# A change to a kernel

A Trainium2 kernel in Tile for eight cores. Each change is traced through the code before it is run; then its result is given, and at the end why.

## The inputs

From the reference program:

~~~python
D_MODEL = 1024
BATCH = 1
SEQ = 512
DEPTH = 1
DA_HEADS = 8
DA_DK = 64
DA_DV = 2 * DA_DK
Q_BLOCK = 128
ML_HEADS = 4
ML_DK = 128
ML_DV = 256
ML_CHUNK = 128
CONV_K = 4
PEER_HEADS = 8
PEER_TOPK = 16
N_KEYS = 128
N_EXPERTS = N_KEYS * N_KEYS
PEER_DKEY = 128
PEER_CHUNK = 128
DA_QK_W = DA_HEADS * 2 * DA_DK
DA_V_W = DA_HEADS * DA_DV
ML_QK_W = ML_HEADS * ML_DK
ML_V_W = ML_HEADS * ML_DV
IN_SIZES = (DA_QK_W, DA_QK_W, DA_V_W, ML_QK_W, ML_QK_W, ML_V_W, ML_V_W,
            ML_HEADS, ML_HEADS, D_MODEL, D_MODEL)
IN_W = sum(IN_SIZES)
ALPHA = (2 * DEPTH) ** 0.25
BETA = (8 * DEPTH) ** -0.25
LN_EPS = 1e-5
kernel_name = "hybrid_diffattn_mlstm_peer_deepnorm_adaln"
~~~

The reference program's inputs, by name, type and shape, before any split over the cores:

~~~text
x: bfloat16 [1, 512, 1024]
c: bfloat16 [1, 1024]
w_ada: bfloat16 [1, 1024, 6144]
b_ada: bfloat16 [1, 6144]
w_in: bfloat16 [1, 1024, 8200]
b_if: bfloat16 [1, 2, 4]
conv_w: bfloat16 [1, 4, 1024]
conv_b: bfloat16 [1, 1024]
da_lambda: bfloat16 [1, 4, 64]
da_subln_g: bfloat16 [1, 128]
ml_norm_g: bfloat16 [1, 1024]
w_br_attn: bfloat16 [1, 1024, 1024]
w_br_mlstm: bfloat16 [1, 1024, 1024]
w_out: bfloat16 [1, 1024, 1024]
ln1_g: bfloat16 [1, 1024]
ln1_b: bfloat16 [1, 1024]
peer_wq: bfloat16 [1, 1024, 1024]
peer_keys: bfloat16 [1, 2, 128, 64]
peer_u: bfloat16 [1, 16384, 1024]
peer_v: bfloat16 [1, 16384, 1024]
ln2_g: bfloat16 [1, 1024]
ln2_b: bfloat16 [1, 1024]
~~~

## The kernel

This version passes the check below. Parts that the changes do not touch are left out, as marked.

~~~python
import math
import numpy as np
import ml_dtypes
import concourse.bass as bass
from concourse import mybir
F32 = mybir.dt.float32
BF = mybir.dt.bfloat16
U32 = mybir.dt.uint32
A = mybir.ActivationFunctionType
O = mybir.AluOpType
X = mybir.AxisListType.X
DBG = None
WARM = 10
WARM2 = 9
U0 = 0
T = 512
D = 1024
G8 = [list(range(8))]
AX = ("core_a", "core_b", "hbm")
ALPHA = 2.0 ** 0.25
EPS = 1e-5
NEG = -1.0e30
OFF = dict(daq=0, dak=1024, dav=2048, mlq=3072, mlk=3584, mlv=4096, mlo=5120,
           mli=6144, mlf=6148, ga=6152, gm=7176)
def input_shard_spec():
    return {
        "peer_u": (None, AX, None),
        "peer_v": (None, AX, None),
    }
def _consts():
    i = np.arange(128)
    eye = np.eye(128, dtype=np.float32)
    mask_n = np.where(i[None, :] <= i[:, None], 0.0, NEG)
    mask_t = np.where(i[:, None] <= i[None, :], 0.0, NEG)
    j16 = np.broadcast_to(np.arange(16)[:, None], (16, 128)).reshape(1, 2048)
    cb = np.concatenate([eye, mask_n, mask_t], 1).astype(ml_dtypes.bfloat16)
    triu = (i[:, None] <= i[None, :]).astype(np.float32)
    pair = 0.5 * ((i[:, None] % 64) == (i[None, :] % 64)).astype(np.float32)
    quad = 0.25 * ((i[:, None] % 32) == (i[None, :] % 32)).astype(np.float32)
    cf = np.concatenate([eye, triu, pair, quad], 1).astype(np.float32)
    code = [j1 * 16 + j2 for j1, n in CAND for j2 in range(n)]
    ci = np.broadcast_to(np.concatenate([i, np.array(code)])[None, :], (128, 178)).astype(np.uint32)
    return cb, cf, np.ascontiguousarray(ci)
CAND = [(0, 16), (1, 8), (2, 5), (3, 4), (4, 3), (5, 2), (6, 2), (7, 2)] + [(j, 1) for j in range(8, 16)]
def kernel(tc, ins, outs):
    nc = tc.nc
    V, S, P, PE = nc.vector, nc.scalar, nc.gpsimd, nc.tensor
    out = outs[0]
    def dump(name, ap):
        if DBG is None:
            return
        t = nc.dram_tensor("dbg_" + name, list(ap.shape), ap.dtype)
        nc.sync.dma_start(t[tuple(slice(None) for _ in ap.shape)], ap)
        DBG["dbg_" + name] = 1
    cbn, cfn, cin = _consts()
# ... lines 56 to 61 left out
    ORD = mybir.DependencyInfo(mybir.DependencyClass.NoSync, mybir.DependencyReason.SCHED_ONLY)
    mm_i = [0]
    SYNC = mybir.DependencyInfo(mybir.DependencyClass.Sync, mybir.DependencyReason.DATA)
    bulk = []
    def load(dst, src, lag=4):
        d = nc.sync.dma_start(out=dst, in_=src)
        if len(bulk) >= lag:
            tc.add_manual_dep(d.ins, bulk[-lag].ins.name, SYNC, reason="bound the queue")
        bulk.append(d)
    def small(dst, src):
        return nc.sync.dma_start(out=dst, in_=src)
    def evac(dst, src):
        mm_i[0] += 1
        if mm_i[0] % 2:
            S.copy(dst, src)
        else:
            V.tensor_copy(dst, src)
    cur = {}
    def open_cc(dsts):
        cur["ctx"] = tc.collective(replica_groups=G8, shared_outs=dsts, sems=len(dsts))
        cur["cc"] = cur["ctx"].__enter__()
        cur["sems"] = list(cur["cc"].sems)
    def close_cc():
        cur["ctx"].__exit__(None, None, None)
    def gather(dst, src, pat="R p f -> S p R f"):
        cc, recv = cur["cc"], cur["sems"].pop(0)
        inc = cc.remote_dma_broadcast_einops(dst, src, remote_sem=recv, repeat=pat)
        cc.wait_inc(recv, inc, acquire=[dst])
    def a2a(dst, src, pat="R P S F -> S P R F"):
        cc, recv = cur["cc"], cur["sems"].pop(0)
        inc = cc.remote_dma_broadcast_einops(dst, src, remote_sem=recv, rearrange=pat)
        cc.wait_inc(recv, inc, acquire=[dst])
    with (
# ... lines 95 to 99 left out
        tc.tile_pool(name="drm", bufs=1, space=bass.MemoryType.DRAM) as drm,
    ):
        def mm_t(bf=False):
            return psm.tile([128, 1024], BF, name="mm") if bf else psm.tile([128, 512], F32, name="mm")
        def tr_t():
            return pst.tile([128, 1024], BF, name="tr")
        def sm_t():
            return pss.tile([128, 512], F32, name="sm")
        cb = kp.tile([128, 384], BF, name="cb")
        cf = kp.tile([128, 512], F32, name="cf")
        cint = kp.tile([128, 178], U32, name="cint")
        cvec = kp.tile([128, 8], BF, name="cvec")
        onesb = kp.tile([1, 512], BF, name="onesb")
        negb = kp.tile([1, 128], BF, name="negb")
        onesf = kp.tile([128, 128], F32, name="onesf")
        mhalf = kp.tile([128, 8], F32, name="mhalf")
# ... lines 116 to 119 left out
        ones2 = kp.tile([2, 1], BF, name="ones2")
# ... lines 121 to 123 left out
        eps2 = kp.tile([1, 2], F32, name="eps2")
# ... lines 125 to 130 left out
        xres = kp.tile([128, 2, 256], BF, name="xres")
        lnr = kp.tile([128, 2, 256], BF, name="lnr")
        lnq = kp.tile([128, 2, 256], BF, name="lnq")
        kn = kp.tile([128, 2, 64], BF, name="kn")
        uT = kp.tile([128, 4, 8, 512], BF, name="uT")
        def u_load(g, lag=2):
            d = nc.sync.dma_start_transpose(out=uT[:, g], in_=ins["peer_u"][0, g * 512:(g + 1) * 512, :])
            tc.add_manual_dep(d.ins, bulk[-lag].ins.name, SYNC, reason="bound the queue")
            bulk.append(d)
        def warm(n):
            wps = mm_t()
            for _ in range(n):
                PE.matmul(wps[:, 0:384], lhsT=ident, rhs=cb[:, 0:384], start=True, stop=True)
        def rsqrt(dst, src):
            P.tensor_tensor(dst, src, mhalf[0:src.shape[0], 0:src.shape[1]], op=O.pow)
        with tc.sbuf_pool(name="ph1", bufs=1) as p1, tc.sbuf_pool(name="ph1b", bufs=2) as p1b:
            wada_src = ins["w_ada"][0].rearrange("(p k) n -> p k n", p=128)
            xs = p1.tile([128, 4, D], BF, name="xs")
            def load_x(tb):
                nc.sync.dma_start(out=xs[:, tb], in_=ins["x"][0, tb * 128:(tb + 1) * 128, :])
# ... lines 151 to 154 left out
            wada1 = p1.tile([128, 8, 256], BF, name="wada1")
            nc.sync.dma_start(out=wada1[:], in_=wada_src[:, :, bass.ds(pid * 256, 256)])
            bada = p1.tile([6, 128], BF, name="bada")
# ... lines 158 to 160 left out
            wn_ = p1.tile([128, 2, D], BF, name="wn")
            wnb = p1.tile([128, 8, 2], BF, name="wnb")
            wn = wn_[:].rearrange("p a d -> p (a d)").rearrange("p (k c) -> p k c", k=8)
            wt = {}
            def load_w(nm, idx):
                wt[nm] = p1.tile([128, 8, 128], BF, name="w_" + nm)
                load(wt[nm][:], win[:, :, bass.ds(idx * 128 + OFF[nm], 128)], 3)
            with nc.allow_non_contiguous_dma(reason="gate columns"):
                load(wnb[:, :, 0:1], win[:, :, bass.ds(head + OFF["mli"], 1)], 2)
                load(wnb[:, :, 1:2], win[:, :, bass.ds(head + OFF["mlf"], 1)], 2)
            load_w("mlq", head)
            load_w("mlk", head)
            small(cf[:], cf_d[:, :])
            cwr = p1.tile([4, 256], BF, name="cwr")
            small(cwr[:, 0:128], ins["conv_w"][0, :, bass.ds(head * 128, 128)])
            small(cwr[:, 128:256], ins["conv_w"][0, :, bass.ds(head * 128 + 512, 128)])
            cbr = p1.tile([1, 256], BF, name="cbr")
            small(cbr[:, 0:128], ins["conv_b"][:, bass.ds(head * 128, 128)])
            small(cbr[:, 128:256], ins["conv_b"][:, bass.ds(head * 128 + 512, 128)])
            bif = p1.tile([128, 2], BF, name="bif")
# ... lines 181 to 186 left out
            lamt = p1.tile([128, 256], BF, name="lamt")
            small(lamt[:], ins["da_lambda"][0].rearrange("a b -> (a b)").partition_broadcast(128))
            grow = p1.tile([2, 128], BF, name="grow")
            small(grow[0:1, :], ins["ml_norm_g"][:, bass.ds(pid * 128, 128)])
            small(grow[1:2, :], ins["da_subln_g"][:, :])
            load_w("mlo", pid)
            cf32 = p1.tile([128, 8], F32, name="cf32")
            th = p1.tile([128, 8], F32, name="cth")
# ... lines 195 to 198 left out
            shl = p1.tile([128, 8, 2], BF, name="shl")
            V.tensor_copy(shl[:, :, 0], th[:])
            V.tensor_sub(shl[:, :, 1], th[:], shl[:, :, 0])
            mods = {nm: kp.tile([128, 8, nj], F32, name=nm) for nm, nj in [("mod1", 2), ("mod2", 4)]}
            yaall = kp.tile([128, 8, 64], BF, name="yaall")
            ymall = kp.tile([128, 8, 128], BF, name="ymall")
            gall = kp.tile([128, 8, 2, 64], BF, name="gall")
            gall_f = gall[:].rearrange("p r a t -> p r (a t)")
            open_cc([mods["mod1"][:]])
            def ada(w, nj, j0, nm, t=None):
                modp = (t or sm_t)()
                for j in range(nj):
                    for k in range(8):
                        PE.matmul(modp[:, 2 * j:2 * j + 2], lhsT=w[:, k, j * 128:(j + 1) * 128], rhs=shl[:, k, :],
                                  start=(k == 0), stop=(k == 7))
                PE.matmul(modp[:, 16:16 + nj], lhsT=bada[:], rhs=ident[0:6, j0:j0 + nj], start=True, stop=True)
                modc = p1.tile([128, nj], F32, name=nm + "c")
                mv = modp[:, 0:2 * nj].rearrange("p (j h) -> p j h", h=2)
                V.reduce_sum(modc[:], mv, axis=X)
                V.tensor_add(modc[:], modc[:], modp[:, 16:16 + nj])
                modall = mods[nm]
                gather(modall[:], modc[:])
                return modall[:].rearrange("p r j -> p (r j)")
            s_sched = tc.manual_schedule(engines={mybir.EngineType.PE, mybir.EngineType.Pool, mybir.EngineType.DVE})
            s_sched.__enter__()
            xh = xs
            sq3 = p1b.tile([128, D], BF, name="p0")
            ag4 = p1.tile([128, 4, 2], F32, name="ag4")
            rs4 = p1.tile([128, 4], F32, name="rs4")
            def x_stats(tb):
                if tb % 2 == 1:
                    acc3 = p1.tile([128, 2], F32, name=f"acc{tb}")
                    S.activation(sq3[:], xs[:, tb], A.Identity, accum_out=acc3[:, 0:1])
                    S.activation(sq3[:], xs[:, tb], A.Square, accum_out=acc3[:, 1:2])
                    V.tensor_scalar(ag4[:, tb], acc3[:], 1.0 / D, None, op0=O.mult)
                    V.scalar_tensor_tensor(ag4[:, tb, 1:2], ag4[:, tb, 0:1], ag4[:, tb, 0:1], ag4[:, tb, 1:2], op0=O.mult, op1=O.subtract, reverse1=True)
                else:
                    st = p1b.tile([128, 2, 6], F32, name="st")
# ... lines 237 to 241 left out
            def x_norm(tb):
                V.tensor_scalar(xh[:, tb], xs[:, tb], ag4[:, tb, 0:1], rs4[:, tb:tb + 1], op0=O.subtract, op1=O.mult)
            hT = p1.tile([128, 8, T], BF, name="hT")
# ... lines 245 to 248 left out
            def x_turn(tb):
                for k in range(8):
                    PE.transpose(tps[k // 2][:, (k % 2) * 512 + tb * 128:(k % 2) * 512 + (tb + 1) * 128],
                                 xh[:, tb, k * 128:(k + 1) * 128], ident)
# ... lines 253 to 266 left out
            sc1p = kp.tile([128, 8], F32, name="sc1p")
            V.tensor_scalar_add(sc1p[:], mod1[:, 8:16], 1.0)
            for k in range(8):
# ... lines 270 to 272 left out
                else:
                    hT_last = V.tensor_scalar(hT[:, k, :], src, sc1p[:, k:k + 1], mod1[:, k:k + 1], op0=O.mult, op1=O.add)
            s_sched.__exit__(None, None, None)
            def after_h(i):
                tc.add_manual_dep(i.ins, hT_last.ins.name, ORD, reason="vector order")
            wada2 = p1.tile([128, 8, 512], BF, name="xs")
            for hh in range(2):
                load(wada2[:, hh * 4:(hh + 1) * 4], wada_src[:, hh * 4:(hh + 1) * 4, bass.ds(pid * 512 + 2048, 512)])
            wg = p1.tile([128, 8, 256], BF, name="wg")
# ... lines 282 to 294 left out
            def load_d(nm, every=0):
                wD[nm] = w16p.tile([128, 8, D], BF, name="w16")
                src = ins[nm][0].rearrange("(k p) n -> p k n", p=128)
                for hh in range(8):
                    load(wD[nm][:, hh:hh + 1], src[:, hh:hh + 1])
                    if every and nm != "peer_wq" and len(smalls) > 8:
                        small(*smalls.pop(0))
            load_d("w_br_attn")
            load_d("w_br_mlstm", 1)
            load_d("w_out", 1)
            def zT(nm):
                ps = mm_t()
                for k in range(8):
                    PE.matmul(ps[:], lhsT=wt[nm][:, k, :], rhs=hT[:, k, :], start=(k == 0), stop=(k == 7))
                return ps
            z_sched = tc.manual_schedule(engines={mybir.EngineType.PE, mybir.EngineType.Pool})
            z_sched.__enter__()
            gif = p1.tile([128, 4, 2], F32, name="gif")
            gps = sm_t()
# ... lines 314 to 319 left out
            biff = p1.tile([128, 2], F32, name="biff")
# ... lines 321 to 323 left out
            ab = p1.tile([128, 4], F32, name="ab")
            V.scalar_tensor_tensor(ab[:], gf, -1.0, gf, op0=O.mult, op1=O.max)
            S.activation(ab[:], ab[:], A.Exp, scale=-1.0)
            S.activation(ab[:], ab[:], A.Ln, bias=1.0)
            lf = p1.tile([128, 4], F32, name="lf")
            V.scalar_tensor_tensor(lf[:], gf, 0.0, ab[:], op0=O.min, op1=O.subtract)
            ex = p1.tile([128, 4], F32, name="ex")
            V.memset(ex[:, 0:1], 0.0)
            V.tensor_tensor_scan(ex[:, 1:4], onesf[:, 0:3], lf[:, 0:3], 0.0, op0=O.mult, op1=O.add)
            qkT, pre_ = {}, {}
            for nm in ["mlq", "mlk"]:
                ps = mlq_ps if nm == "mlq" else zT(nm)
                pre = pre_[nm] = p1.tile([128, 515], BF, name="pre_" + nm)
                V.memset(pre[:, 0:3], 0.0)
                S.copy(pre[:, 3:515], ps[:])
            cw_ps = mm_t()
            for i in range(2):
                PE.matmul(cw_ps[:, i * 5:i * 5 + 4], lhsT=cwr[:, i * 128:(i + 1) * 128], rhs=ident[0:4, 0:4], start=True, stop=True)
                PE.matmul(cw_ps[:, i * 5 + 4:i * 5 + 5], lhsT=cbr[:, i * 128:(i + 1) * 128], rhs=ident[0:1, 0:1], start=True, stop=True)
            cwc = p1.tile([128, 10], F32, name="cwc")
            V.tensor_copy(cwc[:], cw_ps[:, 0:10])
            def conv(nm, ci):
                pre = pre_[nm]
                cv = p1.tile([128, 512], F32, name="cv") if ci else p1.tile([128, 512], F32, name="E0")
                c = lambda j: cwc[:, ci * 5 + j:ci * 5 + j + 1]
                if ci == 0:
                    V.tensor_scalar(cv[:], pre[:, 0:512], c(0), c(4), op0=O.mult, op1=O.add)
                    for j in range(1, 4):
                        V.scalar_tensor_tensor(cv[:], pre[:, j:j + 512], c(j), cv[:], op0=O.mult, op1=O.add)
                else:
                    P.tensor_scalar(cv[:], pre[:, 0:512], c(0), c(4), op0=O.mult, op1=O.add)
                    for j in range(1, 4):
                        cj = p1.tile([128, 512], F32, name="cj")
                        P.tensor_scalar_mul(cj[:], pre[:, j:j + 512], c(j))
                        P.tensor_tensor(cv[:], cv[:], cj[:], op=O.add)
                return cv
            def silu(nm, cv):
                tq = p1.tile([128, 512], F32, name="cj") if nm == "mlk" else p1b.tile([128, 512], F32, name="p1")
                S.activation(tq[:], cv[:], A.Tanh, scale=0.5)
                qkT[nm] = p1.tile([128, 512], BF, name="T_" + nm)
                V.scalar_tensor_tensor(qkT[nm][:], tq[:], 1.0, cv[:], op0=O.add, op1=O.mult)
            cvk = conv("mlk", 1)
            cvq = conv("mlq", 0)
            qT = p1.tile([128, 512], BF, name="qT")
            kT = p1.tile([128, 512], BF, name="kT")
            ps = zT("daq")
            S.mul(qT[:], ps[:], 0.125)
            ps = zT("dak")
            S.copy(kT[:], ps[:])
            cum = sm_t()
            PE.matmul(cum[:, 0:4], lhsT=triu, rhs=lf[:], start=True, stop=False)
            PE.matmul(cum[:, 0:4], lhsT=onesf[:], rhs=ex[:], start=False, stop=True)
            cc_ = p1.tile([128, 4], F32, name="cc_")
            V.tensor_sub(cc_[:], gi, cum[:, 0:4])
            bsb = p1.tile([128, 4], F32, name="bsb")
            V.tensor_sub(bsb[:], gi, cc_[:])
            yaT = p1.tile([128, 8, 64], BF, name="yaT")
            ymT = p1.tile([128, 8, 128], BF, name="ymT")
            P.memset(ymT[:, :, 64:128], 0.0)
            ssq = p1.tile([128, 8], F32, name="ssq")
            s0s = p1.tile([128, 4], F32, name="s0s")
            def scores(qb):
                n = 128 * (qb + 1)
                pr, sm1 = [], None
                for m in range(2):
                    sc = mm_t()
                    PE.matmul(sc[:, 0:n], lhsT=qT[m * 64:(m + 1) * 64, qb * 128:(qb + 1) * 128], rhs=kT[m * 64:(m + 1) * 64, 0:n], start=True, stop=False)
                    PE.matmul(sc[:, n - 128:n], lhsT=ident, rhs=maskN, start=False, stop=True)
                    mx = p1b.tile([128, 1], F32, name=f"mx{m}")
                    V.tensor_reduce(mx[:], sc[:, 0:n], axis=X, op=O.max, negate=True)
                    p = p1b.tile([128, 512], F32, name=f"p{m}")
                    if m == 0:
                        acc = s0s[:, qb:qb + 1]
                    else:
                        sm1 = p1b.tile([128, 1], F32, name="sm1")
                        acc = sm1[:]
                    S.activation(p[:, 0:n], sc[:, 0:n], A.Exp, bias=mx[:], accum_out=acc)
                    pr.append(p)
                return pr, sm1
            a_ins = {}
            def attend_a(qb, pr, sm1):
                n = 128 * (qb + 1)
                V.reciprocal(sm1[:], sm1[:])
                V.tensor_scalar(sm1[:], sm1[:], s0s[:, qb:qb + 1], nlam[:], op0=O.mult, op1=O.mult)
                a = p1b.tile([128, 512], BF, name="a")
                a_ins[qb] = V.scalar_tensor_tensor(a[:, 0:n], pr[1][:, 0:n], sm1[:], pr[0][:, 0:n], op0=O.mult, op1=O.add)
                return a
            def attend_t(qb, a):
                n = 128 * (qb + 1)
                tp = tr_t()
                for kb in range(qb + 1):
                    PE.transpose(tp[:, kb * 128:(kb + 1) * 128], a[:, kb * 128:(kb + 1) * 128], ident)
                aT = p1.tile([128, n], BF, name=f"aT{qb}")
                (S.copy if qb == 3 else V.tensor_copy)(aT[:, 0:n], tp[:, 0:n])
                return aT
            def attend_v(qb, aT):
                for kb in range(qb + 1):
                    PE.matmul(oda[:, qb * 128:(qb + 1) * 128], lhsT=aT[:, kb * 128:(kb + 1) * 128], rhs=vda[:, kb, :], start=(kb == 0), stop=(kb == qb))
            def attend_sq(qb):
                junk = p1b.tile([128, 128], BF, name="junk")
                S.activation(junk[:, 0:128], oda[:, qb * 128:(qb + 1) * 128], A.Square, accum_out=ssq[:, qb:qb + 1])
            vml = p1.tile([128, 4, 129], BF, name="vml")
            vda = p1.tile([128, 4, 128], BF, name="vda")
            V.memset(vml[:, :, 128:129], 1.0)
            def values(tb):
                ps = mm_t()
                for k in range(8):
                    PE.matmul(ps[:, 0:256], lhsT=hT[:, k, tb * 128:(tb + 1) * 128], rhs=wn[:, k, :], start=(k == 0), stop=(k == 7))
                ev = S.copy if tb < 2 else V.tensor_copy
                ev(vda[:, tb, :], ps[:, 128:256])
                ev(vml[:, tb, 0:128], ps[:, 0:128])
            chl = p1.tile([128, 2, 4], BF, name="chl")
            V.tensor_copy(chl[:, 0], cc_[:])
            chi = V.tensor_sub(chl[:, 1], cc_[:], chl[:, 0])
            crow = sm_t()
            for tb in range(4):
                for hl in range(2):
                    PE.matmul(crow[0:1, tb * 128:(tb + 1) * 128], lhsT=chl[:, hl, tb:tb + 1], rhs=ident, start=(hl == 0), stop=(hl == 1))
            lp = p1.tile([128, 2], F32, name="lp")
            ljunk = p1.tile([128, 2, 64], F32, name="ljunk")
            lam4 = lamt[:].rearrange("p (a m d) -> p a m d", a=2, m=2)
            lj = V.tensor_mul(ljunk[:], lam4[:, :, 0, :], lam4[:, :, 1, :])
            tc.add_manual_dep(lj.ins, chi.ins.name, ORD, reason="vector order")
            V.reduce_sum(lp[:], ljunk[:], axis=X)
            nlam = p1.tile([128, 1], F32, name="nlam")
            lpe = p1.tile([128, 2], F32, name="lpe")
            S.activation(lpe[:], lp[:], A.Exp)
            V.scalar_tensor_tensor(nlam[:], lpe[:, 1:2], -0.2, lpe[:, 0:1], op0=O.add, op1=O.subtract)
            st_, aa, aT = {}, {}, {}
            def score(qb):
                st_[qb] = scores(qb)
            def att(qb):
                aa[qb] = attend_a(qb, *st_[qb])
            def tra(qb):
                aT[qb] = attend_t(qb, aa[qb])
            score(3)
            Mr = p1.tile([1, 512], F32, name="Mr")
            V.tensor_tensor_scan(Mr[:], onesf[0:1, 0:1].to_broadcast([1, 512]), crow[0:1, :], 0.0, op0=O.mult, op1=O.max)
            Mhl = p1.tile([1, 2, 512], BF, name="Mhl")
            V.tensor_copy(Mhl[:, 0, :], Mr[:])
            V.tensor_sub(Mhl[:, 1, :], Mr[:], Mhl[:, 0, :])
            score(2)
            values(0)
            silu("mlq", cvq)
            att(3)
            values(1)
            ps = zT("mlo")
            to = p1.tile([128, 512], BF, name="to")
            sgo = p1.tile([128, 512], BF, name="sgo")
            S.activation(to[:], ps[:], A.Tanh, scale=0.5)
            tra(3)
            score(1)
            att(2)
            score(0)
            att(1)
            att(0)
            gates = p1.tile([128, 8, 2, 64], BF, name="gates")
            def gate_z(i):
                ps = mm_t()
                for k in range(8):
                    PE.matmul(ps[:], lhsT=wg[:, k, i * 128:(i + 1) * 128], rhs=hT[:, k, :], start=(k == 0), stop=(k == 7))
                S.activation(gates[:, :, i, :], ps[:].rearrange("p (s t) -> p s t", s=8), A.Tanh, scale=0.5)
            gate_z(0)
            silu("mlk", cvk)
            emp = sm_t()
            for tb in range(4):
                for hl in range(2):
                    PE.matmul(emp[:, tb:tb + 1], lhsT=Mhl[:, hl, tb * 128:(tb + 1) * 128], rhs=onesb[0:1, 0:1], start=(hl == 0), stop=(hl == 1))
            emt = p1.tile([128, 4], F32, name="emt")
            emi = V.tensor_add(emt[:], bsb[:], emp[:, 0:4])
            tc.add_manual_dep(emi.ins, a_ins[0].ins.name, ORD, reason="vector order")
            S.activation(emt[:], emt[:], A.Exp, scale=-1.0)
            bps = mm_t()
            for hl in range(2):
                PE.matmul(bps[:], lhsT=negb[:], rhs=Mhl[:, hl, :], start=(hl == 0), stop=(hl == 1))
            PT = p1.tile([128, 4, 512], BF, name="PT")
            Es = []
            for j in range(4):
                n = 512 - 128 * j
                E = p1.tile([128, n], F32, name=f"E{j}")
                S.activation(E[:], bps[:, j * 128:512], A.Exp, bias=cc_[:, j:j + 1])
                P.affine_select(out=E[:, 0:128], in_=E[:, 0:128], pattern=[[1, 128]], compare_op=O.is_ge, fill=0.0, base=0, channel_multiplier=-1)
                Es.append(E)
            tra(2)
            values(2)
            tra(1)
            values(3)
            tra(0)
            def pt_block(j):
                n = 512 - 128 * j
                sp = mm_t()
                PE.matmul(sp[:, 0:n], lhsT=qkT["mlk"][:, j * 128:(j + 1) * 128], rhs=qkT["mlq"][:, j * 128:512], start=True, stop=True)
                V.scalar_tensor_tensor(PT[:, j, j * 128:512], sp[:, 0:n], 0.25 * 128 ** -0.5, Es[j][:], op0=O.mult, op1=O.mult)
            pt_block(0)
            pt_block(1)
            gml = p1.tile([128, 2], F32, name="gml")
            gmp = emp
            PE.matmul(gmp[:, 8:10], lhsT=grow[:], rhs=ident[0:2, 0:2], start=True, stop=True)
            V.tensor_scalar_mul(gml[:, 0:1], gmp[:, 8:9], 0.5)
            V.tensor_scalar_mul(gml[:, 1:2], gmp[:, 9:10], 0.8)
            oda = sm_t()
            for qb in range(4):
                attend_v(qb, aT[qb])
            for qb in range(4):
                attend_sq(qb)
            sa = p1.tile([128, 4], F32, name="sa")
            V.scalar_tensor_tensor(s0s[:], s0s[:], EPS, s0s[:], op0=O.mult, op1=O.mult)
            V.scalar_tensor_tensor(sa[:], ssq[:, 0:4], 1.0 / 128, s0s[:], op0=O.mult, op1=O.add)
            rsqrt(sa[:], sa[:])
            pt_block(2)
            pt_block(3)
            gate_z(1)
            V.tensor_scalar(sgo[:], to[:], 1.0, gml[:, 0:1], op0=O.add, op1=O.mult)
            open_cc([yaall[:], ymall[:], gall_f, mods["mod2"][:]])
            nums, ybs = [], []
            nq = p1.tile([128, 4], F32, name="nq")
            def num(tb):
                nu = mm_t()
                for j in range(tb + 1):
                    PE.matmul(nu[:, 0:129], lhsT=PT[:, j, tb * 128:(tb + 1) * 128], rhs=vml[:, j, :], start=(j == 0), stop=(j == tb))
                nums.append(nu)
                junk = p1b.tile([128, 128], BF, name="junk")
                S.activation(junk[:, 0:128], nu[:, 0:128], A.Square, accum_out=ssq[:, 4 + tb:5 + tb])
                V.tensor_copy(nq[:, tb:tb + 1], nu[:, 128:129])
                yb = p1.tile([128, 128], BF, name=f"yb{tb}")
                V.tensor_copy(yb[:], nu[:, 0:128])
                ybs.append(yb)
            def den():
                V.scalar_tensor_tensor(nq[:], nq[:], -1.0, nq[:], op0=O.mult, op1=O.max)
                V.tensor_max(nq[:], nq[:], emt[:])
                V.scalar_tensor_tensor(nq[:], nq[:], 0.5 * EPS, nq[:], op0=O.mult, op1=O.mult)
                V.scalar_tensor_tensor(nq[:], ssq[:, 4:8], 1.0 / 256, nq[:], op0=O.mult, op1=O.add)
                V.tensor_copy(dhl[:, 0], nq[:])
                V.tensor_sub(dhl[:, 1], nq[:], dhl[:, 0])
            dhl = p1.tile([128, 2, 4], BF, name="dhl")
            tpm = tr_t()
            for tb in range(4):
                num(tb)
            den()
            warm(6)
            tp = tr_t()
            yan = p1.tile([128, 4, 128], BF, name="yan")
            V.tensor_tensor(yan[:], oda[:].rearrange("p (q d) -> p q d", q=4), sa[:].unsqueeze(2).to_broadcast([128, 4, 128]), op=O.mult)
            for qb in range(4):
                PE.transpose(tp[:, qb * 128:(qb + 1) * 128], yan[:, qb], ident)
            V.tensor_scalar_mul(yaT[:].rearrange("p s t -> p (s t)"), tp[:, 0:512], gml[:, 1:2])
            a2a(yaall[:], yaT[:])
            for tb in range(4):
                PE.transpose(tpm[:, tb * 128:(tb + 1) * 128], ybs[tb][:], ident)
            V.tensor_mul(ymT[:, :, 0:64], tpm[:, 0:512].rearrange("p (s t) -> p s t", s=8), sgo[:].rearrange("p (s t) -> p s t", s=8))
            dn = mm_t()
            for tb in range(4):
                PE.matmul(dn[0:2, tb * 128:(tb + 1) * 128], lhsT=dhl[:, :, tb], rhs=ident, start=True, stop=True)
            S.copy(ymT[0:2, :, 64:128], dn[0:2, :].rearrange("p (s t) -> p s t", s=8))
            a2a(ymall[:], ymT[:])
            a2a(gall_f, gates[:].rearrange("p s a t -> p s (a t)"))
            mod2 = ada(wada2, 4, 2, "mod2", mm_t)
            m2hl = kp.tile([128, 2, 32], BF, name="m2hl")
            rowsq = kp.tile([128, 3, 256], F32, name="rowsq")
            def mod_row(q):
                rp = mm_t()
                for j in range(2):
                    for hl in range(2):
                        for dq in range(4):
                            c = q * 8 + dq * 2 + j
                            PE.matmul(rp[dq * 32:(dq + 1) * 32, j * 128:(j + 1) * 128], lhsT=m2hl[:, hl, c:c + 1].to_broadcast([128, 32]), rhs=ident,
                                      start=(hl == 0), stop=(hl == 1), tile_position=(0, dq * 32))
                S.activation(rowsq[:, q, :], rp[:, 0:256], A.Identity, scale=(0.5 if q == 0 else 1.0), bias=(1.0 if q == 2 else 0.0))
            close_cc()
            ymv = ymall[:].rearrange("p (a b) c -> p a b c", b=2)
            load_d("peer_wq", 1)
            while smalls:
                small(*smalls.pop(0))
        with tc.sbuf_pool(name="ph2b", bufs=4, reuse_waits="tile") as p2b, tc.sbuf_pool(name="ph2", bufs=1, reuse_waits="tile") as p2:
            gate4 = gall[:].rearrange("p (a g) b t -> p a g b t", g=2)
            pa = mm_t()
            warm(9)
            for j in range(8):
                for r in range(8):
                    PE.matmul(pa[:, j * 64:(j + 1) * 64], lhsT=wD["w_br_attn"][:, r, j * 128:(j + 1) * 128], rhs=yaall[:, r, :], start=(r == 0), stop=(r == 7))
                if j == 3:
                    rp = sm_t()
                    for r in range(8):
                        PE.matmul(rp[r // 2 % 2 * 64:r // 2 % 2 * 64 + 64, r // 4:r // 4 + 1], lhsT=ymall[0:2, r, 64:128], rhs=ones2[:], start=(r % 2 == 0), stop=(r % 2 == 1))
                    rn = kp.tile([128, 2], F32, name="rn")
                    V.tensor_copy(rn[:], rp[:, 0:2])
                    rsqrt(rn[:], rn[:])
                    rhl = kp.tile([128, 2, 2], BF, name="rhl")
                    V.tensor_copy(rhl[:, 0], rn[:])
                    rhi = V.tensor_sub(rhl[:, 1], rn[:], rhl[:, 0])
            irep = p2.tile([128, 128, 16], BF, name="irep")
            P.iota(irep[:], pattern=[[1, 128], [0, 16]], base=0, channel_multiplier=0, allow_small_or_imprecise_dtypes=True)
            j16 = p2b.tile([128, 16, 128], BF, name="t4k")
            P.iota(j16[:], pattern=[[1, 16], [0, 128]], base=0, channel_multiplier=0, allow_small_or_imprecise_dtypes=True)
            warm(1)
            rb = mm_t()
            for h in range(4):
                for hl in range(2):
                    PE.matmul(rb[:, h * 64:(h + 1) * 64], lhsT=rhl[:, hl, h // 2:h // 2 + 1].to_broadcast([128, 128]), rhs=ident[:, h % 2 * 64:h % 2 * 64 + 64], start=(hl == 0), stop=(hl == 1))
            warm(5)
            ymn = kp.tile([128, 8, 64], BF, name="ymn")
            ymni = V.tensor_tensor(ymn[:].rearrange("p (a b) t -> p a b t", b=2), ymv[:, :, :, 0:64],
                            rb[:, 0:256].rearrange("p (a t) -> p a t", a=4).unsqueeze(2).to_broadcast([128, 4, 2, 64]), op=O.mult)
            m2i = V.tensor_copy(m2hl[:, 0], mod2)
            tc.add_manual_dep(m2i.ins, ymni.ins.name, ORD, reason="vector order")
            V.tensor_sub(m2hl[:, 1], mod2, m2hl[:, 0])
            ya_ = p2.tile([128, 8, 64], F32, name="ya_")
            yai = V.scalar_tensor_tensor(ya_[:].rearrange("p (a b) t -> p a b t", b=2), gate4[:, :, 0], 1.0, pa[:].rearrange("p (a b t) -> p a b t", a=4, b=2), op0=O.add, op1=O.mult)
            tc.add_manual_dep(yai.ins, ymni.ins.name, ORD, reason="vector order")
            ym_ = p2.tile([128, 8, 64], F32, name="ym_")
            yT = p2.tile([128, 8, 64], BF, name="yT")
            for jh in range(2):
                js = slice(jh * 4, jh * 4 + 4)
                pm = mm_t()
                for j in range(4):
                    for r in range(8):
                        PE.matmul(pm[:, j * 64:(j + 1) * 64], lhsT=wD["w_br_mlstm"][:, r, (jh * 4 + j) * 128:(jh * 4 + j + 1) * 128], rhs=ymn[:, r, :], start=(r == 0), stop=(r == 7))
                ymi = V.scalar_tensor_tensor(ym_[:, js].rearrange("p (a b) t -> p a b t", b=2), gate4[:, jh * 2:jh * 2 + 2, 1], 1.0, pm[:, 0:256].rearrange("p (a b t) -> p a b t", a=2, b=2), op0=O.add, op1=O.mult)
                if jh:
                    tc.add_manual_dep(ymi.ins, yti.ins.name, SYNC, reason="order")
                yti = V.tensor_add(yT[:, js], ya_[:, js], ym_[:, js])
            mod_row(0)
            po = [mm_t(), mm_t()]
            for h in range(2):
                for k in range(8):
                    for dq in range(4):
                        PE.matmul(po[h][dq * 32:(dq + 1) * 32, 0:256], lhsT=yT[:, k, h * 32:(h + 1) * 32], rhs=wD["w_out"][:, k, dq * 256:(dq + 1) * 256],
                                  start=(k == 0), stop=(k == 7), tile_position=(0, dq * 32))
            class LNorm:
                def __init__(self, nm, src, st=None):
                    self.nm, self.src = nm, src
                    if st is None:
                        st = p2.tile([128, 6], F32, name=nm + "st")[:]
                        V.bn_stats(st, src)
                    self.ag = p2.tile([128, 2], F32, name=nm + "ag")
                    V.bn_aggr(self.ag[:], st)
                    V.scalar_tensor_tensor(self.ag[:, 1:2], self.ag[:, 0:1], self.ag[:, 0:1], self.ag[:, 1:2], op0=O.mult, op1=O.add)
                def mix(self):
                    pp = self.pp = sm_t()
                    PE.matmul(pp[:, 0:2], lhsT=onesf[0:1, :], rhs=eps2[:], start=True, stop=False)
                    PE.matmul(pp[:, 0:2], lhsT=quadf, rhs=self.ag[:], start=False, stop=True)
                def apply(self, dst, g, b):
                    mu = p2.tile([128, 2], F32, name=self.nm + "mu")
                    V.tensor_copy(mu[:], self.pp[:, 0:2])
                    var = p2.tile([128, 1], F32, name=self.nm + "var")
                    V.scalar_tensor_tensor(var[:], mu[:, 0:1], mu[:, 0:1], mu[:, 1:2], op0=O.mult, op1=O.subtract, reverse1=True)
                    rsqrt(var[:], var[:])
                    sc = p2b.tile([128, 256], F32, name="scr")
                    V.scalar_tensor_tensor(sc[:], self.src, mu[:, 0:1], g, op0=O.subtract, op1=O.mult)
                    return V.scalar_tensor_tensor(dst, sc[:], var[:], b, op0=O.mult, op1=O.add)
            keysT = p2.tile([128, 128], BF, name="keysT")
            u1 = p2.tile([128, 2, 256], F32, name="u1")
            x1q = p2.tile([128, 2, 256], F32, name="x1q")
            h2 = p2.tile([128, 2, 256], BF, name="h2")
            h2T = p2.tile([128, 2, 8, 32], BF, name="h2T")
            h2t = p2.tile([128, 2, 8, 256], BF, name="h2all")
            h2v = h2t[:].rearrange("p h r (k t) -> p h r k t", k=8)
            def resid(h):
                V.tensor_mul(u1[:, h], po[h][:, 0:256], rowsq[:, 0, :])
                V.scalar_tensor_tensor(u1[:, h], xres[:, h], ALPHA, u1[:, h], op0=O.mult, op1=O.add)
                return LNorm(f"l1{h}", u1[:, h])
            l1, l2 = {}, {}
            l1[0] = resid(0)
            tp = tr_t()
            PE.transpose(tp[:, 0:128], kn[:].rearrange("n a d -> n (a d)"), ident)
            S.copy(keysT[:], tp[:, 0:128])
            mod_row(1)
            warm(2)
            l1[0].mix()
            l1[1] = resid(1)
            mod_row(2)
            warm(5)
            l1[0].apply(x1q[:, 0], lnr[:, 0, :], lnr[:, 1, :])
            l1[1].mix()
            warm(4)
            l2[0] = LNorm("l20", x1q[:, 0])
            l1[1].apply(x1q[:, 1], lnr[:, 0, :], lnr[:, 1, :])
            l2[0].mix()
            l2[1] = LNorm("l21", x1q[:, 1])
            gsend = [w16p.tile([128, 8, 16, 64], BF, name="w16")[:].rearrange("p s e t -> p (s e t)").rearrange("p (h s e t) -> p h s e t", h=2, s=8, e=16)][0]
            grecv = [w16p.tile([128, 8, 16, 64], BF, name="w16")[:].rearrange("p s e t -> p (s e t)").rearrange("p (h s e t) -> p h s e t", h=2, s=8, e=16)][0]
            def send_h2(h):
                tp = tr_t()
                for j in range(2):
                    PE.transpose(tp[:, j * 128:(j + 1) * 128], h2[:, h, j * 128:(j + 1) * 128], ident)
                S.copy(h2T[:, h].rearrange("p (q j) t -> p j q t", j=2), tp[:, 0:256].rearrange("p (j q t) -> p j q t", j=2, q=4))
                gather(h2t[:, h], h2T[:, h].rearrange("p k t -> p (k t)"))
            l2[0].apply(h2[:, 0], rowsq[:, 2, :], rowsq[:, 1, :])
# ... lines 712 to 726 left out
            qpT = p2.tile([128, 8, 64], BF, name="qpT")
            S.copy(qpT[:].rearrange("p h t -> p (h t)"), pq[:])
            actT = w16p.tile([128, 16, 512], BF, name="w16")
            act_first, act_ps = [], {}
            def act_block(e, h=None, mid=None):
                if h != 1:
                    act_ps[e] = mm_t()
                ps = act_ps[e][:].rearrange("p (r h t) -> p h r t", r=8, h=2)
                for kk in range(8):
                    w = uT[:, e // 4, kk, (e % 4) * 128:(e % 4 + 1) * 128]
                    if mid and kk == 6:
                        mid()
                    if h is None:
                        mm_ins = PE.matmul(ps, lhsT=w, rhs=h2v[:, :, :, kk, :], start=(kk == 0), stop=(kk == 7))
                    else:
                        mm_ins = PE.matmul(ps[:, h], lhsT=w, rhs=h2v[:, h, :, kk, :], start=(kk == 0), stop=(kk == 7))
                    if not act_first:
                        act_first.append(mm_ins.ins.name)
                if h != 0:
                    S.activation(actT[:, e, :], act_ps[e][:], A.Gelu)
            a_sched = tc.manual_schedule(engines={mybir.EngineType.Activation})
            a_sched.__enter__()
            act_block(0, 0)
            ss = p2.tile([128, 2, 4, 128], U32, name="ss")
            sv = p2.tile([128, 2, 4, 16], F32, name="sv")
# ... lines 752 to 767 left out
            siu = p2.tile([128, 2, 4, 16], U32, name="siu")
            V.tensor_scalar(siu[:], sv[:].bitcast(U32), 127, None, op0=O.bitwise_and)
            sirep = p2b.tile([128, 16, 8, 16], BF, name="t4k")
            S.copy(sirep[:], siu[:].rearrange("p a g j -> p j (a g)").unsqueeze(3).to_broadcast([128, 16, 8, 16]))
            act_block(3)
            cand = p2.tile([128, 4, 50], F32, name="cand")
# ... lines 774 to 782 left out
            cv = p2.tile([128, 4, 16], F32, name="cv")
# ... lines 784 to 788 left out
            ef = p2.tile([128, 4, 16], F32, name="ef")
            V.tensor_tensor(ef[:], cv[:], cv[:, :, 0:1].to_broadcast([128, 4, 16]), op=O.subtract)
            S.activation(ef[:], ef[:], A.Exp)
            jj = p2.tile([128, 2, 4, 16], U32, name="jj")
            V.tensor_scalar(jj[:, 0], cv[:].bitcast(U32), 255, 4, op0=O.bitwise_and, op1=O.logical_shift_right)
            V.tensor_scalar(jj[:, 1], cv[:].bitcast(U32), 15, None, op0=O.bitwise_and)
            jf = p2.tile([128, 128], BF, name="jf")
            V.tensor_copy(jf[:], jj[:].rearrange("p i g k -> p (i g k)"))
            eq = p2b.tile([128, 16, 128], BF, name="t4k")
# ... lines 798 to 801 left out
            vals = p2.tile([128, 192], BF, name="vals")
            V.tensor_tensor(vals[:, 0:128], eq[:, 0], eq[:, 1], op=O.add)
            es = p2.tile([128, 4], F32, name="es")
# ... lines 805 to 808 left out
            vsel = p2.tile([128, 3, 64], BF, name="vsel")
            def sel():
                vps = sm_t()
                for hh in range(2):
                    for q in range(3):
                        PE.matmul(vps[hh * 64:(hh + 1) * 64, q * 64:(q + 1) * 64], lhsT=vals[:, q * 64:(q + 1) * 64], rhs=ident[:, hh * 64:(hh + 1) * 64], start=True, stop=True)
                V.tensor_copy(vsel[:].rearrange("p q t -> p (q t)"), vps[:, 0:192])
            def g_chunk(q):
                oa = p2b.tile([128, 128, 16], BF, name="t4k")
                ob = p2b.tile([128, 128, 16], BF, name="t4k")
# ... lines 819 to 841 left out
            for e in range(14, 16):
                act_block(e)
            a_sched.__exit__(None, None, None)
            z_sched.__exit__(None, None, None)
            close_cc()
            vt = p2.tile([128, 16, D], BF, name="vt")
            vsrc = ins["peer_v"][0].rearrange("(e p) d -> p e d", p=128)
            for q in range(16):
                d = nc.sync.dma_start(out=vt[:, q:q + 1], in_=vsrc[:, q:q + 1])
                tc.add_manual_dep(d.ins, bulk[-4].ins.name, SYNC, reason="after the exchange")
                bulk.append(d)
            wTt = w16p.tile([128, 2, 16, 256], BF, name="w16")
# ... lines 854 to 859 left out
            yfb = w16p.tile([128, 2, 2, 2048], BF, name="w16")
# ... lines 861 to 869 left out
            oall = p2.tile([128, 2, 8, 256], BF, name="h2all")
            f3 = lambda ap: ap.rearrange("p r a t -> p r (a t)")
            open_cc([f3(yfr[0][0]), f3(yfr[0][1]), f3(yfr[1][0]), oall[:, 0], f3(yfr[1][1]), f3(yfr[1][2])] + [oall[p:p + 32, 1] for p in range(0, 128, 32)])
            def chunk(ps, h, dc, es):
                for e in es:
                    PE.matmul(ps[:, 0:256], lhsT=vt[:, e, dc * 128:(dc + 1) * 128], rhs=wTt[:, h, e, :], start=(e == 0), stop=(e == 15))
            def put(ps, h, i, a):
                dc = pieces[h][i][a]
                src, g = ps[:, 0:256].rearrange("p (s t) -> p s t", s=8), mod2[:, 24 + dc:25 + dc]
                S.activation(yfT[h][i][:, :, a, :], src, A.Copy, scale=g)
            def send(h, i):
                a2a(f3(yfr[h][i]), f3(yfT[h][i]))
            def piece(h, i, mid=None):
                for a, dc in enumerate(pieces[h][i]):
                    if a == 1 and mid:
                        mid()
                    ps = mm_t()
                    chunk(ps, h, dc, range(16))
                    put(ps, h, i, a)
                send(h, i)
            o1 = p2.tile([128, 2, 256], F32, name="o1")
            ost = p2.tile([128, 2, 2, 6], F32, name="ost")
            ob_ = p2.tile([128, 2, 256], BF, name="ob_")
            ys = {}
            def reduce_piece(h, i):
                for a, dc in enumerate(pieces[h][i]):
                    dq, j = dc // 2, dc % 2
                    for r in range(8):
                        red = PE.matmul(ys[h][dq * 32:(dq + 1) * 32, j * 128:(j + 1) * 128], lhsT=yfr[h][i][:, r, a, :], rhs=ident, start=(r == 0), stop=(r == 7), tile_position=(0, dq * 32))
                return red
            def stats(h, j):
                cs = slice(j * 128, (j + 1) * 128)
                V.scalar_tensor_tensor(o1[:, h, cs], x1q[:, h, cs], ALPHA, ys[h][:, cs], op0=O.mult, op1=O.add)
                V.bn_stats(ost[:, h, j, :], o1[:, h, cs])
            late = []
            def finish(h):
# ... lines 906 to 910 left out
                for dq in range(4):
                    if h == 1 and dq % 1 == 0:
                        ps = slice(dq * 32, dq * 32 + 32)
                        gather(oall[ps, h], ob_[ps, h])
                    eng = nc.sync if dq % 2 == 0 else nc.scalar
                    d = eng.dma_start(out=out[0].rearrange("(r h t) d -> h t r d", r=8, h=2)[h][:, :, dq * 256:(dq + 1) * 256], in_=oall[dq * 32:(dq + 1) * 32, h])
                    if h == 0:
                        late.append(d)
            f_sched = tc.manual_schedule(engines={mybir.EngineType.PE})
            f_sched.__enter__()
            ps4 = [mm_t() for _ in range(4)]
            for a in range(4):
# ... lines 923 to 932 left out
            def second():
                reduce_piece(0, 1)
                stats(0, 1)
# ... lines 936 to 943 left out
            for d in late:
                tc.add_manual_dep(d.ins, red.ins.name, SYNC, reason="after the last exchange")
            stats(1, 1)
            finish(1)
            close_cc()
            f_sched.__exit__(None, None, None)
~~~

## The check

Each version is built for the chip and then run in the instruction-level simulator with its race detector on. The run must end, and the outputs must be finite and agree with the reference within bounds. A version can fail by a data race, a semaphore race, a deadlock, NaN or inf, wrong values, a read of memory that it has not written, or a refusal by the build. The simulator fills memory that was never written with NaN and refuses most reads of bytes that still belong to an earlier tile. Tile gives a tile its slot at its first write; tiles of one tag take their slots in the order in which the code first writes them, while other ready work may be reordered; a deadlock over slots is found when the kernel is built.

## Change 1, to the kernel above

~~~diff
--- before.py
+++ after.py
@@ -456,25 +456,27 @@
                 aa[qb] = attend_a(qb, *st_[qb])
             def tra(qb):
                 aT[qb] = attend_t(qb, aa[qb])
+            y_sched = tc.manual_schedule(engines={mybir.EngineType.DVE, mybir.EngineType.Activation})
+            y_sched.__enter__()
             score(3)
             Mr = p1.tile([1, 512], F32, name="Mr")
             V.tensor_tensor_scan(Mr[:], onesf[0:1, 0:1].to_broadcast([1, 512]), crow[0:1, :], 0.0, op0=O.mult, op1=O.max)
+            score(2)
             Mhl = p1.tile([1, 2, 512], BF, name="Mhl")
             V.tensor_copy(Mhl[:, 0, :], Mr[:])
+            values(0)
+            att(3)
             V.tensor_sub(Mhl[:, 1, :], Mr[:], Mhl[:, 0, :])
-            score(2)
-            values(0)
+            values(1)
             silu("mlq", cvq)
-            att(3)
-            values(1)
+            att(2)
             ps = zT("mlo")
+            tra(3)
+            score(1)
+            score(0)
             to = p1.tile([128, 512], BF, name="to")
             sgo = p1.tile([128, 512], BF, name="sgo")
             S.activation(to[:], ps[:], A.Tanh, scale=0.5)
-            tra(3)
-            score(1)
-            att(2)
-            score(0)
             att(1)
             att(0)
             gates = p1.tile([128, 8, 2, 64], BF, name="gates")
@@ -483,15 +485,14 @@
                 for k in range(8):
                     PE.matmul(ps[:], lhsT=wg[:, k, i * 128:(i + 1) * 128], rhs=hT[:, k, :], start=(k == 0), stop=(k == 7))
                 S.activation(gates[:, :, i, :], ps[:].rearrange("p (s t) -> p s t", s=8), A.Tanh, scale=0.5)
+            silu("mlk", cvk)
             gate_z(0)
-            silu("mlk", cvk)
             emp = sm_t()
             for tb in range(4):
                 for hl in range(2):
                     PE.matmul(emp[:, tb:tb + 1], lhsT=Mhl[:, hl, tb * 128:(tb + 1) * 128], rhs=onesb[0:1, 0:1], start=(hl == 0), stop=(hl == 1))
             emt = p1.tile([128, 4], F32, name="emt")
             emi = V.tensor_add(emt[:], bsb[:], emp[:, 0:4])
-            tc.add_manual_dep(emi.ins, a_ins[0].ins.name, ORD, reason="vector order")
             S.activation(emt[:], emt[:], A.Exp, scale=-1.0)
             bps = mm_t()
             for hl in range(2):
@@ -575,6 +576,7 @@
             for tb in range(4):
                 PE.matmul(dn[0:2, tb * 128:(tb + 1) * 128], lhsT=dhl[:, :, tb], rhs=ident, start=True, stop=True)
             S.copy(ymT[0:2, :, 64:128], dn[0:2, :].rearrange("p (s t) -> p s t", s=8))
+            y_sched.__exit__(None, None, None)
             a2a(ymall[:], ymT[:])
             a2a(gall_f, gates[:].rearrange("p s a t -> p s (a t)"))
             mod2 = ada(wada2, 4, 2, "mod2", mm_t)
~~~

### Trace

1. The diff, hunk by hunk.
 - Hunk 1a opens `y_sched`, a manual schedule for DVE and Activation, before `score(3)`. PE and Pool are already manual under `z_sched`.
 - Hunk 1b reorders the block: score 3, scan, score 2, `Mhl` high, values 0, att 3, `Mhl` low, values 1, silu mlq, att 2, `zT("mlo")`, tra 3, score 1, score 0, Tanh into `to`, att 1, att 0. Tags: `mm`, `tr`, `p0`, `p1`, `a`, `sm1`, `mx0`, `mx1`.
 - Hunk 2 puts `silu("mlk")` before `gate_z(0)` and drops the ORD edge from `emi` to `a_ins[0]`.
 - Hunk 3 closes `y_sched` after the `S.copy` into `ymT[0:2]`.

2. Does a moved read precede its writer? `Mr` precedes both `Mhl` writes, and both precede `emp`. Each `att(q)` follows its `score(q)`, and each `tra(q)` its `att(q)`. `silu` reads `cvq` and `cvk`, written above. `to` is read only by `sgo`, later. No name is lost.

3. Can tag `p1` (two slots) stall? `silu("mlq")` also takes it. First writes: score 3 slot 0, score 2 slot 1, silu slot 0, score 1 slot 1, score 0 slot 0. The third needs att 3, the fourth att 2, the fifth silu's DVE read. All stand earlier, so the tag clears. `p0` and `sm1` need att 3 for score 1 and att 2 for score 0, also earlier.

4. Can tag `a` (two slots) stall? att 3 and att 2 fill it; att 1 needs `tra(3)`, which is earlier. att 0 needs the transposes of `tra(2)`, which are written later, so the DVE stops at att 0. PE must reach tra 2 without later DVE work. Before it stand `gate_z(0)`, `emp` and `bps`. `emp` reads `Mhl`, already written; `gate_z(0)` and `bps` reuse banks read by values, scores or mlo; `tra(2)` writes another tr tile, and that of tra 3 is copied by ACT before the score 1 exps. None needs `emi` or the mlk silu. PE passes and att 0 resumes.

5. Is the removed ORD edge a lost wait? It was NoSync, an order on one engine. Manual DVE order now puts att 0 before `emi`, so it is replaced. The data wait on `emp` is Tile's.

6. Tag `mm`: who frees the mlo bank? PE writes, in order: mlo, score 1 m0, score 1 m1, score 0 m0, score 0 m1, five tiles. The only reader of mlo is `S.activation(to[:], ps[:], A.Tanh, scale=0.5)`. That line formerly stood before `tra(3)`; now it follows both scores, and ACT order is fixed.

7. Trips with four slots: values 0 and values 1 are copied by ACT early. mlo takes slot 2, score 1 slots 3 and 0, score 0 m0 slot 1. Score 0 m1 needs slot 2. PE waits there for the Tanh. ACT has the score 0 m1 Exp before the Tanh, and that Exp reads the bank PE cannot write. That is a closed cycle of PE and ACT. In the old version ACT was free and the Tanh came first. With five slots all five tiles fit, and the cycle is absent.

8. How many slots has `mm`? The pool lines are left out. The Trainium skill's PSUM page gives 8 banks of 2 KiB per partition; each `mm`, `tr` and `sm` tile is one bank. With one bank at least for each other tag, `mm` has at most 6. `ps4` wants four at once in the last phase, so four is the natural low end; four, two and two would use all eight. The printed lines do not settle it.

9. The rest of the section: `bps` is read by four Exps after `emt`, which waits on `emi`, freed by step 4. With four slots pt 1 needs the `bps` bank, and those Exps do not need pt 1. The `num` tiles are read in place by ACT and DVE. `tpm` is first written after `tp` has been read. `E0` reuses the `cvq` slot after silu's read. These orders are acyclic.

10. Weighing: reads and ordering edges hold, and the `a` stall resolves. The one serious place is the mlo bank held across four score tiles with the Tanh behind their Exps. With four mm banks it is a certain cycle met while building; with five it passes. The forecast leans to the deadlock, with real doubt over the unseen count.

Verdict before the run: it deadlocks (chance of passing: 43 in 100).

### Result

The version passed the check.

## Why change 1 passed

A near version deadlocked:

~~~text
concourse.bass_interp.DeadlockException: Deadlock detected!
Tile p1_635 (needed by I-636, InstActivation from kernel.py::362) is waiting for a slot of tag 'p1' (without tag= or offset=, a tile's tag is its name) of pool 'ph1b' (bufs=2); all of that tag's slots are held by p1_617, p1_632.
If the tiles on a line above must be live at the same time, raise bufs= for their tag or give some of them another tag.
Core 0, ins I-638, InstTensorScalarPtr from kernel.py::364 deadlocked waiting for instruction I-636, InstActivation from kernel.py::362 to complete in instruction I-638
[cut]
~~~

From that version to this one:

~~~diff
--- before.py
+++ after.py
@@ -469,4 +469,5 @@
             V.tensor_sub(Mhl[:, 1, :], Mr[:], Mhl[:, 0, :])
             values(1)
+            silu("mlq", cvq)
             att(2)
             ps = zT("mlo")
@@ -474,5 +475,4 @@
             score(1)
             score(0)
-            silu("mlq", cvq)
             to = p1.tile([128, 512], BF, name="to")
             sgo = p1.tile([128, 512], BF, name="sgo")
~~~

The tight place is tag `p1` of pool `ph1b`, with two slots (message). `silu("mlq", cvq)` takes one for `tq`, and each `scores` takes one for `p1`.

In this version the first writes run score 3, score 2, silu, score 1, score 0. The first two fill the slots. `att(3)` precedes the silu and frees one. The silu's own `V.scalar_tensor_tensor` and then `att(2)` precede scores 1 and 0 and free the two that these need. Under `y_sched` DVE keeps that written order, so each release precedes the write that needs it.

The near version puts the silu after `score(0)`. `att(3)` and `att(2)` have run, but score 1 and score 0 hold both slots: p1_617 and p1_632, the two tiles of the tag that the code makes just before p1_635. `att(1)` and `att(0)` would free them, yet on DVE they come after the silu's own read, I-638 (InstTensorScalarPtr). I-638 waits for I-636, the silu's Tanh, which waits for a slot for p1_635. The cycle is closed.

The rule comes from the message and the code: a tile waits while all its tag's slots are held, and a fixed engine order cannot bring a later release forward. In the kernel before the change, the silu stood before `score(1)`, and DVE was not held to written order there. The build stops the near version, so nothing reaches a chip.

The trace in hindsight. Step 3 visited the deciding place and closed it correctly, though its pairing of each write with one numbered slot ("the fourth att 2, the fifth silu's DVE read") assumes the same rotation as step 7: score 1 may take whichever slot is free first, and both releases stand earlier. Step 7 went wrong: "Score 0 m1 needs slot 2". It assumed that `mm` slots are taken in rotation, so that only the Tanh on the mlo bank could release one.

The message speaks of a tag whose slots are all "held by" named tiles; here, once the tag's earlier tiles have been first written, a tile waits for a slot only when none is free. The score 1 m0 tile is read by its `V.tensor_reduce` and its Exp, both placed before the Tanh and independent of it. Once they run, its bank can serve score 0 m1. So even four banks give no cycle on that reading, and step 8's search for the count decided nothing; the actual count is not printed. Step 10's "With four mm banks it is a certain cycle" falls with step 7. Step 9's "pt 1 needs the `bps` bank" rests on the same rotation, harmlessly. The readers in `scores` showed the early release before the run.

To carry over. When a manual schedule fixes an engine's order, list for each shared tag the first writes and check that every needed release made by that engine stands earlier on it, and that one made by another engine can be reached without the waiting write or the work behind it; in straight code without `offset=`, once the tag's earlier tiles have been first written, call a tag blocked only if every slot is still held by a tile with an unfinished read or write.
